# A change to a kernel

A Trainium2 kernel in Tile. Each change is traced through the code before it is run; then its result is given, and at the end why.

## The inputs

From the reference program:

~~~python
D_MODEL = 1024
BATCH = 1
SEQ = 256
DEPTH = 2
D_MIX = D_MODEL
HEAD_DIM = 64
N_Q_HEADS = 8
N_KV_HEADS = 2
GQA_GROUP = N_Q_HEADS // N_KV_HEADS
D_ATTN = N_Q_HEADS * HEAD_DIM
D_KV = N_KV_HEADS * HEAD_DIM
WINDOW = 128
ATT_BLOCK = 128
N_BUCKETS = 32
MAX_DISTANCE = 128
D_CONV = D_MIX // 4
CONV_WIDTH = 3
D_SGU = D_MIX // 4
SGU_GROUPS = 4
SGU_GROUP_DIM = D_SGU // SGU_GROUPS
SGU_CHUNK = 128
IN_SPLITS = (D_ATTN, D_KV, D_KV, D_CONV, D_CONV, D_CONV, D_SGU, D_SGU)
D_IN = D_ATTN + 2 * D_KV + 3 * D_CONV + 2 * D_SGU
PEER_HEADS = 8
PEER_TOPK = 16
N_KEYS = 128
N_EXPERTS = N_KEYS * N_KEYS
PEER_QDIM = 256
PEER_HALF = PEER_QDIM // 2
PEER_TOKEN_BLOCK = 128
EPS = 1e-6
NEG_INF = -1e30
kernel_name = "hybrid_conv_swa_sgu_peer_adaln"
_drawn_inputs = setup_inputs
def setup_inputs(seed: int = 0) -> dict:
    key = jax.random.key(seed)
    ks = jax.random.split(key, 20)
    f32 = jnp.float32
    nrm = lambda k, shape, s: jax.random.normal(k, shape, f32) * s
    return {
        "x": nrm(ks[0], (BATCH, SEQ, D_MODEL), 1.0),
        "c": nrm(ks[1], (BATCH, D_MODEL), 1.0),
        "rel_bias": nrm(ks[2], (N_BUCKETS, N_Q_HEADS), 0.5),
        "w_ada": nrm(ks[3], (DEPTH, D_MODEL, 6 * D_MODEL), 0.5 * D_MODEL ** -0.5),
        "b_ada": nrm(ks[4], (DEPTH, 6 * D_MODEL), 0.02),
        "norm1_g": 1.0 + nrm(ks[5], (DEPTH, D_MODEL), 0.02),
        "norm2_g": 1.0 + nrm(ks[6], (DEPTH, D_MODEL), 0.02),
        "w_in": nrm(ks[7], (DEPTH, D_MODEL, D_IN), D_MODEL ** -0.5),
        "q_norm_g": 1.0 + nrm(ks[8], (DEPTH, HEAD_DIM), 0.02),
        "k_norm_g": 1.0 + nrm(ks[9], (DEPTH, HEAD_DIM), 0.02),
        "attn_sink": nrm(ks[10], (DEPTH, N_Q_HEADS), 0.5),
        "conv_w": nrm(ks[11], (DEPTH, CONV_WIDTH, D_CONV), CONV_WIDTH ** -0.5),
        "sgu_w": nrm(ks[12], (DEPTH, SGU_GROUPS, SGU_CHUNK, SGU_CHUNK), SGU_CHUNK ** -0.5),
        "sgu_b": 1.0 + nrm(ks[13], (DEPTH, SGU_GROUPS, SGU_CHUNK), 0.02),
        "out_norm_g": 1.0 + nrm(ks[14], (DEPTH, D_MIX), 0.02),
        "w_out": nrm(ks[15], (DEPTH, D_MIX, D_MODEL), D_MIX ** -0.5),
        "peer_wq": nrm(ks[16], (DEPTH, D_MODEL, PEER_HEADS * PEER_QDIM), D_MODEL ** -0.5),
        "peer_sub_keys": nrm(ks[17], (DEPTH, PEER_HEADS, 2, N_KEYS, PEER_HALF), PEER_HALF ** -0.5),
        "peer_down": nrm(ks[18], (DEPTH, N_EXPERTS, D_MODEL), D_MODEL ** -0.5),
        "peer_up": nrm(ks[19], (DEPTH, N_EXPERTS, D_MODEL), 0.5 * PEER_HEADS ** -0.5),
    }
def setup_inputs(seed=0):
    import zlib
    import numpy as np
    out = dict(_drawn_inputs(seed))
    spreads = {}
    factors = {'norm1_g': 5.384,
     'norm2_g': 8.0,
     'q_norm_g': 8.0,
     'k_norm_g': 8.0,
     'attn_sink': 8.0,
     'sgu_b': 8.0,
     'out_norm_g': 6.218}
    for name, (base, spread) in spreads.items():
        noise = np.random.default_rng([zlib.crc32(name.encode()), seed]).standard_normal(out[name].shape)
        drawn = base * np.exp(spread * noise) if base else spread * noise
        out[name] = __import__('jax').numpy.asarray(drawn.astype(out[name].dtype))
    for name, factor in factors.items():
        out[name] = (out[name] * factor).astype(out[name].dtype)
    return out
~~~

## The kernel

This version passes the check below. Parts that the changes do not touch are left out, as marked.

~~~python
from collections import deque
from contextlib import ExitStack
import concourse.bass as bass
import concourse.tile as tile
from concourse import mybir
from concourse._compat import with_exitstack
from concourse.masks import make_identity
F32 = mybir.dt.float32
F32R = mybir.dt.float32r
F16 = mybir.dt.float16
U32 = mybir.dt.uint32
AF = mybir.ActivationFunctionType
OP = mybir.AluOpType
AX = mybir.AxisListType
P = 128
DEPTH = 2
S = 256
DC = 8
D = 1024
EPS = 1e-6
GATE_SCALE = 2.0 ** 14
# ... lines 22 to 25 left out
RAW = 7
AHEAD = 300
GROUPS = ("q0", "q1", "kv", "sv", "cc", "ch", "cb", "su")
IN_ORDER = ('q0', 'q1', 'kv', 'sv', 'cc', 'ch', 'cb', 'su')
WHOLE_IN = ((0, 1, 2, 3, 4, 5, 6, 7, 8, 9, 10, 11, 12, 13, 14, 15), (0, 1))
WHOLE_PQ = (0, 1)
WHOLE_OUT = ((4, 5), ())
OUT_ORDER = ((4, 5, 1, 0, 2, 6, 7, 3), (4, 5, 0, 3, 2, 1, 6, 7))
PLAN0 = ((5, 'qk_sums'), (7, 'k_norm lg01'), (8, 'exp sm01'), (9, 'v_tok lg00 sm00'), (10, 'lg10 lg11'), (11, 'pt01 pt00 cz'), (12, 'sm11 inv0 sm10 sg'), (13, 'pt10 pt11 pv0 inv1 ao0'), (14, 'cy as0 gs4 pv1 an0'), (15, 'gn4 mix'), (16, 'ao1 as1 sqrt'), (18, 'an1'), (19, 'gs6'), (20, 'gn6'))
# ... lines 35 to 57 stand in the diff
FILL = 1.5
FILL_DOWN = (2.2, 2.1)
EARLY = (112, 116, 96, 100, 64, 68)
SUMS_AT = 5
def token_sets(n):
    out, off = [], 0
    for m in (64, 32, 16, 8):
        if n & m:
            out.append((off, m))
            off += m
    assert off == n and len(out) <= 3
    return out
@with_exitstack
def hybrid_trunk(ctx: ExitStack, tc: tile.TileContext, x_in, c_in, vec_in, w_ada, w_in, w_out, w_pq,
                 keys, down, down_rows, up, rel_bias, sgu_w, sgu_b, out):
    nc = tc.nc
    consts = ctx.enter_context(tc.tile_pool(name="consts", bufs=1))
    stream = ctx.enter_context(tc.tile_pool(name="stream", bufs=1))
    work = ctx.enter_context(tc.tile_pool(name="work", bufs=1))
    psum = ctx.enter_context(tc.tile_pool(name="psum", bufs=1, space=bass.MemoryType.PSUM))
    dram = ctx.enter_context(tc.tile_pool(name="dram", bufs=1, space=bass.MemoryType.DRAM))
# ... lines 79 to 87 left out
    nc.vector.scalar_tensor_tensor(centre, bdiag, -1.0 / 64, ident, op0=OP.mult, op1=OP.add)
# ... lines 89 to 91 left out
    iota2 = consts.tile([P, P, 2], F16, name="iota2")
    nc.gpsimd.iota(iota2, pattern=[[1, P], [0, 2]], base=0, channel_multiplier=0,
                   allow_small_or_imprecise_dtypes=True)
    iota16 = consts.tile([P, 16, 16], F16, name="iota16")
    nc.gpsimd.iota(iota16, pattern=[[1, 16], [0, 16]], base=0, channel_multiplier=0,
                   allow_small_or_imprecise_dtypes=True)
    vec = consts.tile([P, DEPTH, NVEC], F32, name="vec")
    nc.scalar.dma_start(vec, vec_in)
    arena = consts.tile([P, 128, S], F32, name="arena")
    flat = arena.rearrange("p a b -> p (a b)")
    picks = consts.tile([P, S // 4, 2, 4], F16, name="picks")
    parts = consts.tile([P, 2, S], F32, name="parts")
    chosen = consts.tile([P, 2, P], F32, name="chosen")
    pairs = consts.tile([P, 2, S - min(DENSE)], F32, name="pairs")
    fold = [consts.tile([P, S - t], F32, name=f"fold{n}") for n, t in enumerate(DENSE)]
    for n, t in enumerate(DENSE):
# ... lines 108 to 113 stand in the diff
        for s in shape:
            n *= s
        v = flat[:, at:at + n]
        if len(shape) == 2:
            v = v.rearrange("p (a b) -> p a b", b=shape[1])
        elif len(shape) == 3:
            v = v.rearrange("p (a b c) -> p a b c", b=shape[1], c=shape[2])
        return v
# ... lines 122 to 145 left out
    R_ON = [region(at * S, D).bitcast(F16).rearrange("p (k c) -> p k c", k=4) for at in (112, 116)]
    assert max(DENSE) * P <= 88 * S
    R_HX = region(88 * S, DC, S)
    SLOTS_OPEN = [region(at * S, D) for at in (96, 104)]
    SLOTS_UP = [region(at * S, D) for at in (88, 92, 112, 116)]
# ... lines 151 to 153 left out
    R_OH = region(104 * S, 4, S).rearrange("p a b -> p (a b)").bitcast(F16).rearrange(
        "p (h i k) -> p h i k", h=8, i=16)
    R_TE = region(64 * S, 16, S).rearrange("p a b -> p (a b)").bitcast(F16).rearrange(
# ... lines 157 to 161 left out
    jobs = deque()
    ready = deque()
    raws = {}
    cact = region(123 * S, 4, S).rearrange("p a b -> p (a b)")
    nc.sync.dma_start(cact, bass.AP(tensor=c_in.tensor, offset=c_in.offset, ap=[[0, P], [1, D]]))
    nc.sync.dma_start(X, x_in)
    nc.scalar.activation(cact, cact, AF.Silu)
    class Src:
# ... lines 170 to 174 left out
        aside = 0
# ... lines 176 to 179 left out
    def dma_ahead(upto):
        while Src.loaded < min(upto, len(Src.seq)):
            kind, src, raw = Src.seq[Src.loaded]
            if kind == "aside":
                raw = stream.tile([P, D], F32, name="aside", tag=("hi", "lo")[Src.aside % 2], bufs=3)
                Src.aside += 1
            elif kind != "early":
                raw = stream.tile([P, D], F32, name="raw", tag="raw", bufs=RAW)
            if kind == "second":
                Src.later.append((Src.loaded, raw, src))
            else:
                nc.sync.dma_start(raw, src)
            raws[Src.loaded] = raw
            Src.loaded += 1
    fills = deque(), deque()
    def run_fill(budget):
        Src.credit = min(budget, Src.credit + budget)
        while (fills[0] or fills[1]) and Src.credit > 0:
# ... lines 198 to 225 stand in the diff
        n = 8
        if layer == 0 and col < G1:
            n = 1
        ada_end(layer, col, n)
    def ada_end(layer, col, n):
        if (col + 1) % n == 0:
            lo = col + 1 - n
            m = mods[layer][:, lo:lo + n]
            nc.vector.tensor_add(m, m, vec[:, layer, V_ADA + lo:V_ADA + lo + n])
            if lo // 8 in (SC1 // 8, SC2 // 8):
                at = lo % 8 + (V_N1 if lo // 8 == SC1 // 8 else V_N2)
                nc.vector.scalar_tensor_tensor(m, m, 1.0, vec[:, layer, at:at + n], op0=OP.add, op1=OP.mult)
    def load_more(k):
        while Src.loaded < min([len(Src.seq)] + Src.limits) and (Src.ring[Src.loaded + 1] == Src.ring[Src.loaded]
                                             or Src.ring[Src.loaded] <= Src.ring[k + 1] + RAW - 2):
            dma_ahead(Src.loaded + 1)
    def cast_step(late=None):
# ... lines 243 to 246 left out
        while Src.later and Src.ring[Src.later[0][0]] <= Src.ring[k + 1] - 1 + RAW - QUEUE_LAG:
            nc.scalar.dma_start(*Src.later.pop(0)[1:])
        kind, _, arg = Src.seq[k]
        raw = raws.pop(k)
        Src.cast += 1
        if kind == "aside":
            Src.asides.append((k, lambda: ada_chunk(arg[0], arg[1], raw)))
        elif kind == "ada":
            ada_chunk(arg[0], arg[1], raw)
        elif kind in ("whole", "early", "second"):
            ready.append((raw, None))
        else:
            hi = stream.tile([P, D], F32R, name="hi", tag="hi", bufs=3)
            lo = stream.tile([P, D], F32R, name="lo", tag="lo", bufs=3)
            def low():
                if arg is None:
                    nc.vector.tensor_sub(lo, raw, hi.bitcast(F32))
                else:
                    nc.vector.scalar_tensor_tensor(lo, raw, arg, hi.bitcast(F32), op0=OP.mult,
                                                   op1=OP.subtract)
            with tc.high_priority(offset=AHEAD):
                if arg is None:
                    nc.scalar.copy(hi, raw)
                else:
                    nc.scalar.activation(hi, raw, AF.Copy, scale=arg)
                if late is None:
                    low()
                else:
                    late.append(low)
            ready.append((hi, lo))
        load_more(k)
        return True
    def run_aside(least=4):
        if Src.asides and Src.asides[0][0] <= Src.cast - least:
            Src.asides.popleft()[1]()
    def run_late(late):
        while late:
            late.pop(0)()
    def next_chunk(ahead=2, late=None):
        while len(ready) < 1 + ahead and cast_step(late):
            pass
        return ready.popleft()
    mods = [consts.tile([P, 48], F32, name=f"mod{i}") for i in range(DEPTH)]
    def ada(layer, groups, kind="ada"):
        return [(kind, w_ada[layer, p], (layer, p)) for g in groups for p in range(8 * g, 8 * g + 8)]
    def mix(a, b, first=0, last=None):
        last = len(a) if last is None else last
        o, used = list(a[:first]), 0
        for n, t in enumerate(a[first:]):
            o.append(t)
            want = min(len(b), len(b) * (n + 1) // max(1, last - first))
            o += b[used:want]
            used = want
        return o + b[used:]
    def mats(src, layer, n, kind="mat"):
        return [(kind, src[layer, p], None) for p in range(n)]
    seq = []
    for layer in range(DEPTH):
        body = [("whole" if n in WHOLE_IN[layer] else "mat", w_in[layer, n], None) for n in range(16)]
        tail = [("whole" if k in WHOLE_OUT[layer] else "mat", w_out[layer, k], vec[:, layer, V_OG + k:V_OG + k + 1])
                for k in OUT_ORDER[layer]]
        if layer == 0:
            first = []
            for d in range(DC):
                first += [("ada", w_ada[0, o + d], (0, o + d)) for o in (SC1, SH1)]
            head = [("early", b[1], region(at * S, 4, S).rearrange("p a b -> p (a b)"))
                    for b, at in zip(body, EARLY)]
# ... lines 314 to 326 stand in the diff
            un = mix(un, aside[len(ASIDES_AT[layer]):], *ASIDES_UP)
        Src.starts.append(len(seq))
        seq += dn + un
    Src.seq = seq
    for t in seq:
        Src.ring.append(Src.ring[-1] + was if Src.ring else 0)
        was = t[0] not in ("early", "aside")
    Src.ring.append(Src.ring[-1] + was)
    dma_ahead(RAW)
    def products(dst, w, cols, k, start, stop, **kw):
        hi, lo = w
        if lo is None:
# ... lines 339 to 343 left out
    def part(w, whole, d):
        return (whole[:, d, :],) if w[1] is None else (hh[:, 0, d, :S], hh[:, 1, d, :S])
# ... lines 346 to 349 left out
    def bank(tag, bufs):
        return psum.tile([P, 512], F32, name=tag, tag=tag, bufs=bufs)
# ... lines 352 to 355 left out
        ps = bank("g", 2)
# ... lines 357 to 361 left out
        nc.scalar.activation(spare, after, func, scale=0.0, bias=eps)
    def updates(acc, mod, g):
        return [lambda d=d: nc.vector.scalar_tensor_tensor(
            X[:, d, :], acc[d // 2][:, (d % 2) * S:(d % 2 + 1) * S], mod[:, g + d:g + d + 1], X[:, d, :],
            op0=OP.mult, op1=OP.add) for d in range(DC)]
# ... lines 367 to 370 left out
    def inv_rms(ss):
        r = work.tile([P, 2], F32, name="rn", tag="rn", bufs=2)
        rstd(r, ss[:, :2], D)
        return spread(r)[:, :S]
    def scaled(dst, mod, sc, sh, rs, d):
        nc.vector.scalar_tensor_tensor(R_H[:, d, :], X[:, d, :], mod[:, sc + d:sc + d + 1], rs,
                                       op0=OP.mult, op1=OP.mult)
        nc.scalar.activation(dst, R_H[:, d, :], AF.Identity, bias=mod[:, sh + d:sh + d + 1])
    def first_norm():
# ... lines 380 to 386 left out
        scaled(R_HF[:, 0, :], mods[0], SC1, SH1, rs, 0)
        return [lambda d=d: (cast_step(), cast_step(), scaled(R_HF[:, d, :], mods[0], SC1, SH1, rs, d)) if d else None
                for d in range(DC)]
    def bridge(layer, sc, sh, update, late):
        mod = mods[layer]
        w = [next_chunk(ahead=0)[0] for _ in range(2)]
        ps = [bank("ch", 2) for _ in range(2)]
        ss = bank("g", 2)
        nc.scalar.copy(R_U[:, :, S], mod[:, sh:sh + DC])
# ... lines 396 to 408 left out
        for d in range(DC):
            nc.scalar.activation(R_U[:, d, :S], X[:, d, :], AF.Copy, scale=mod[:, sc + d:sc + d + 1])
# ... lines 411 to 421 left out
        r = work.tile([P, 2], F32, name="rn", tag="rn", bufs=2)
        rstd(r, ss[:, :2], D)
# ... lines 424 to 427 left out
        shift = work.tile([P, 2], F32, name="shift", tag="shift", bufs=2)
        y = R_M[:, 1:3, :]
        def outputs():
            nc.scalar.copy(R_M[:, 3, :], rs)
            for j in range(2):
                nc.scalar.copy(shift[:, j:j + 1], ps[j][:, S:S + 1])
# ... lines 434 to 439 left out
        def low(d):
            nc.vector.scalar_tensor_tensor(hh[:, 1, d, :S], R_H[:, d, :], mod[:, sh + d:sh + d + 1],
                                           hh[:, 0, d, :S].bitcast(F32), op0=OP.add, op1=OP.subtract)
# ... lines 443 to 460 left out
    def first_chunks(ps, steps):
        n = 2 * len(ps)
        w = [next_chunk(ahead=0) for _ in range(n)]
        for d in range(DC):
            steps[d]()
# ... lines 466 to 468 left out
    def tables(layer, after=None):
        if after is not None:
            for r in (R_BIAS, R_SW, R_SB):
                nc.scalar.copy(r[:, 0, 0:1], after)
# ... lines 473 to 477 left out
    def tables_rest(layer):
# ... lines 479 to 481 left out
        qg = work.tile([P, 1], F32, name="qg", tag="qg", bufs=1)
        nc.vector.tensor_scalar(qg, vec[:, layer, V_QG:V_QG + 1], 0.125, None, op0=OP.mult)
        return qg
    def other_form(layer):
        if layer == 0 and len(WHOLE_IN[0]) < 16:
            for d in range(0, DC, 2):
                nc.scalar.copy(hh[:, 0, d:d + 2, :S], R_HF[:, d:d + 2, :])
                nc.vector.tensor_sub(hh[:, 1, d:d + 2, :S], R_HF[:, d:d + 2, :], hh[:, 0, d:d + 2, :S].bitcast(F32))
    def mixing(layer, qg, update=None, late=None):
# ... lines 491 to 497 left out
        def evac(n, ps):
            pair = GROUPS.index(IN_ORDER[n])
# ... lines 500 to 510 left out
        def qk_sums():
            ss = bank("g", 2)
            for b in range(2):
                for c in range(5):
                    at = (b * 4 + c) * 2 if c < 4 else 16 + 2 * b
# ... lines 516 to 535 left out
        def logits(b, kv):
# ... lines 537 to 539 left out
            for c0 in range(0, 4, per):
# ... lines 541 to 545 left out
                for c in range(c0, c0 + per):
                    h, at = 4 * kv + c, (b * 4 + c) * 2 + kv
# ... lines 548 to 550 left out
        def softmax(b, kv):
# ... lines 552 to 554 left out
            nc.vector.tensor_scalar(m[:, 1, hs], m[:, 0, hs], -1.0, None, op0=OP.mult)
            nc.vector.tensor_sub(m[:, 2, hs], sink[:, hs], m[:, 0, hs])
            for h in range(4 * kv, 4 * kv + 4):
                nc.scalar.activation(ls[b][:, h, :], ls[b][:, h, :], AF.Exp, bias=m[:, 1, h:h + 1],
                                     accum_out=m[:, 3, h:h + 1])
# ... lines 560 to 562 left out
        def p_trans(b, kv):
            for sb in range(b + 1):
# ... lines 565 to 568 left out
                at = kv if b == 0 else 2 + 2 * sb + kv
                nc.scalar.copy(R_PT[:, at, :], ps)
        pvs = {}
        def pv(b, kv):
# ... lines 573 to 575 left out
            for sb in range(b + 1):
                at = kv if b == 0 else 2 + 2 * sb + kv
                nc.tensor.matmul(pvs[b][rows, :], R_VT[:, sb, rows], R_PT[:, at, :], start=(sb == 0),
                                 stop=(sb == b))
        def inv_sum(b):
            nc.scalar.copy(R_RX.rearrange("p c (k i) -> p c k i", k=2),
# ... lines 582 to 586 left out
            nc.scalar.copy(R_RB[:, b, :], ps)
# ... lines 588 to 593 left out
        def attn_sums(b):
# ... lines 595 to 598 left out
            r = work.tile([P, 1], F32, name="ra", tag="ra", bufs=2)
            rstd(r, ps[:, 0:1], 512)
            return r
        def whole_norm(chunks, t, r):
            for c in chunks:
                nc.vector.scalar_tensor_tensor(R_M[:, c, t], R_Y[:, c, t], vec[:, layer, V_OG + c:V_OG + c + 1],
                                               r, op0=OP.mult, op1=OP.mult)
        def attn_norm(b, r):
# ... lines 607 to 613 left out
            for c in range(0, 4, 4 // n):
# ... lines 615 to 617 left out
                nc.scalar.copy(hh[:, 0, cs, t], R_YS[:, cs, t])
                nc.vector.tensor_sub(hh[:, 1, cs, t], R_YS[:, cs, t], hh[:, 0, cs, t].bitcast(F32))
        def sgu_norm():
            ps = bank("g", 2)
            for b in range(2):
                for c in range(2):
                    at = (2 * b + c) * P
                    nc.tensor.matmul(ps[:, at:at + P], R_P[:, 6 + c, b * P:(b + 1) * P], centre,
                                     start=True, stop=True)
            st = work.tile([P, 8], F32, name="st", tag="st", bufs=1)
# ... lines 628 to 633 left out
        def sgu_mix():
            ps = bank("g", 2)
            for c in range(2):
                for b in range(2):
                    at = (2 * c + b) * P
                    for g in range(2):
                        rows = slice(64 * g, 64 * g + 64)
                        nc.tensor.matmul(ps[rows, at:at + P],
# ... lines 642 to 647 left out
        def conv_z():
            nc.vector.tensor_mul(R_Z[:, :, 2:], R_P[:, 8:10, :], R_P[:, 10:12, :])
            for c in range(2):
                wv = lambda j: vec[:, layer, V_CONV + 3 * c + j:V_CONV + 3 * c + j + 1]
                nc.vector.tensor_scalar(R_CV[:, c, :], R_Z[:, c, 0:S], wv(0), None, op0=OP.mult)
                for j in (1, 2):
                    nc.vector.scalar_tensor_tensor(R_CV[:, c, :], R_Z[:, c, j:j + S], wv(j), R_CV[:, c, :],
                                                   op0=OP.mult, op1=OP.add)
        def conv_y():
            nc.vector.tensor_mul(R_Y[:, 4:6, :], R_CV, R_P[:, 12:14, :])
        def group_sums(a):
# ... lines 659 to 664 left out
            r = work.tile([P, 2], F32, name="rg", tag="rg", bufs=2)
            rstd(r, ps[:, :2], 256)
            return r
        def group_norm(a, r):
# ... lines 669 to 674 left out
            nc.scalar.copy(hh[:, 0, cs, :S], R_YS[:, cs, :])
            nc.vector.tensor_sub(hh[:, 1, cs, :S], R_YS[:, cs, :], hh[:, 0, cs, :S].bitcast(F32))
        bufs = {}
        def chunk(n):
            if n % 2 == 0:
                bufs[n // 2] = bank("ch", 2)
            chunk_mm(bufs[n // 2][:, (n % 2) * S:(n % 2 + 1) * S], next_chunk())
# ... lines 682 to 684 left out
        tasks = {
            "qk_sums": qk_sums, "v_tok": v_tok, "k_norm": k_norm, "sg": sgu_norm, "mix": sgu_mix,
# ... lines 687 to 701 left out
        plan = {at: names.split() for at, names in (PLAN0, PLAN1)[layer]}
        def run_tasks(at):
            for name in plan.get(at, ()):
                tasks[name]()
        if layer == 0:
# ... lines 707 to 710 left out
            for n, ps in enumerate(pss):
                evac(n, ps)
        else:
            first = 4
            outputs, second_pair = bridge(layer, SC1, SH1, update, late)
            ps = bank("acc", 4)
            second_pair(ps)
            first_q(*outputs())
# ... lines 719 to 728 stand in the diff
                    evac(n // 2, bufs[n // 2])
            run_tasks(n)
        run_tasks(16)
        acc = [bank("acc", 4) for _ in range(4)]
        late = []
# ... lines 734 to 741 stand in the diff
                manual.enter_context(tc.manual_schedule())
                w = next_chunk()
                cast_step()
                cast_step(late)
            for d in range(DC):
                products(acc[d // 2][:, (d % 2) * S:(d % 2 + 1) * S], w, slice(d * P, (d + 1) * P),
# ... lines 748 to 752 left out
    def retrieval(layer, update, late):
        known.clear()
        T = DENSE[layer]
# ... lines 756 to 764 left out
            for s, v, ix, scr in items:
                nc.vector.max_index(out=ix[:, 8:], in_max=v[:, 8:], in_values=scr)
        def top_keys(b, hps):
            top16([(R_S[:, b, hp, :], R_TS[:, b, hp * 16:(hp + 1) * 16],
                    R_TI[:, b, hp * 16:(hp + 1) * 16].bitcast(U32), R_SCR[:, hp % 2, :P]) for hp in hps])
        best = R_PK[:, 0, :]
# ... lines 771 to 776 stand in the diff
            t = R_TI[:, b, h * 32:(h + 1) * 32].bitcast(U32).rearrange("p (j i) -> p j i", j=2)
            nc.gpsimd.tensor_copy(R_TE[:, b, h], t[:, :, :, None].to_broadcast([P, 2, 16, 16]))
        narrowed = region(99 * S, P).bitcast(F16).rearrange("p (h j i) -> p h j i", h=8, j=2)
        def narrow():
            nc.vector.tensor_copy(narrowed.rearrange("p h j i -> p (h j i)"), R_TI[:, 0].bitcast(U32))
        def cand(b):
# ... lines 783 to 793 left out
        def ranks():
            p, u = pos.bitcast(U32), tmp[:, 0, :]
            nc.vector.tensor_scalar(u.bitcast(U32), p, 3, None, op0=OP.logical_shift_right)
            nc.vector.tensor_copy(tmp[:, 1, :], p)
            nc.vector.tensor_copy(u, u.bitcast(U32))
            p = tmp[:, 1, :]
            nc.vector.tensor_scalar(u, u, 1.0, 0.0, op0=OP.subtract, op1=OP.max)
            nc.vector.scalar_tensor_tensor(u, p, 64.0, u, op0=OP.subtract, op1=OP.max)
            nc.vector.tensor_copy(rank[:, 0], u)
            g = tmp[:, 2, :]
            nc.vector.tensor_scalar(g, p, 15.5, -8.0, op0=OP.is_gt, op1=OP.mult)
            nc.vector.scalar_tensor_tensor(u, u, 1.0, g, op0=OP.add, op1=OP.mult)
# ... lines 806 to 811 left out
        def times(b, j):
            index = R_TE[:, 1, :, j] if b else narrowed[:, :, j, :, None].to_broadcast([P, 8, 16, 16])
            nc.vector.tensor_tensor(R_OH, R_OH, index, op=OP.mult)
# ... lines 815 to 828 left out
        def choose():
            nc.vector.scalar_tensor_tensor(chosen[:, 0, :], sel[:, 1, :], float(P), sel[:, 0, :], op0=OP.mult,
                                           op1=OP.add)
            nc.vector.tensor_copy(chosen[:, 1, :], sel[:, 2, :])
        def to_picks(b):
            ps = bank("g", 2)
            for j in range(3):
                nc.tensor.transpose(ps[:, j * P:(j + 1) * P], sel[:, j, :], ident)
# ... lines 837 to 849 stand in the diff
                for j in range(2):
                    hp = 2 * pair + j
                    at = (2 * b + j) * P
                    nc.tensor.matmul(ps[:, at:at + P], R_QT[:, hp, b * P:(b + 1) * P],
                                     R_KEYS[:, hp, :], start=True, stop=True)
            nc.scalar.copy(R_S[:, :, 2 * pair:2 * pair + 2, :].rearrange("p b h n -> p b (h n)"),
                           ps.rearrange("p (b n) -> p b n", b=2))
            for b in range(2):
                fills[b].append((2.45, lambda b=b: top_keys(b, (2 * pair, 2 * pair + 1))))
        outputs, second_pair = bridge(layer, SC2, SH2, update, late)
        ps = bank("acc", 4)
        second_pair(ps)
        y, shift = outputs()
        for i in range(2):
            nc.scalar.activation(R_QT[:, i, :], y[:, i, :], AF.Identity, bias=shift[:, i:i + 1])
        nc.gpsimd.dma_start(x_dram, X.rearrange("p a b -> p (a b)"))
        shifts = mods[layer][:, SH2:SH2 + DC]
        preload(AF.Gelu, R_H[:, DC - 1, 0:1])
        manual.close()
# ... lines 869 to 880 stand in the diff
                    chunk_mm(ps[:, j * S:(j + 1) * S], next_chunk())
                    run_fill(FILL)
            nc.scalar.copy(R_QT[:, 2 * pair:2 * pair + 2, :].rearrange("p a b -> p (a b)"), ps)
            scores(pair - 1)
        def rest():
            scores(7)
            Src.limits.pop(0)
            for b in (1, 0):
                fill = fills[b]
                if b == 1:
                    for h in range(8):
                        fill.append((0.0, lambda h=h: expand(1, h)))
                else:
                    fill.append((0.3, narrow))
                if b == 1:
                    fill.append((0.0, lambda: Src.limits.clear()))
                fill.append((0.95, lambda b=b: cand(b)))
                for h in (0, 4):
                    fill.append((3.8, lambda h=h: top_cand(range(h, h + 4))))
                fill.append((0.3, exponents))
                fill.append((2.0, ranks))
                for j in range(2):
                    fill.append((1.2, lambda j=j: match(j)))
                    fill.append((1.2 if b else 2.2, lambda b=b, j=j: times(b, j)))
                    fill.append((1.6, lambda j=j: total(j)))
                fill.append((0.7, gate))
                if b == 1:
                    fill.append((0.2, choose))
                fill.append((0.5, lambda b=b: known.append(lambda: to_picks(b))))
        return rest
    def experts(layer, rest):
        T = DENSE[layer]
        TS = S - T
        SETS = token_sets(TS)
        NG = T // 4
        acts = flat[:, :P * T].rearrange("p (i t) -> p i t", t=T)
        R_WHERE, R_DOTS = (region(127 * S, 2, TS)[:, n, :] for n in range(2))
        onehots = {}
        spots = work.tile([P, 4, D], F32, name="spots", tag="hh", bufs=1)
        R_DX = R_SUM = [spots[:, n, :] for n in range(len(SETS))]
        R_DROW = spots[:, 3, :]
        beyond = [region(at * S, D) for at in (80, 84) if at * S >= P * T]
        passing = []
        free = deque([spots[:, n, :] for n in range(len(SETS), 3)] + [region(108 * S, D)] + beyond)
        held = {}
        known_to = [0]
        retired = []
        def release(row):
            if not any(row is r for r in retired):
                free.append(row)
        def dot_rows():
            for half in range(2):
                ps = bank("g", 2)
                for d in range(4):
                    nc.tensor.transpose(ps[:TS, d * P:(d + 1) * P], R_HX[:, 4 * half + d, T:], ident)
                nc.scalar.copy(R_DROW[:TS, half * 512:(half + 1) * 512], ps[:TS, :])
        def dot_spread(s):
            off, n = SETS[s]
            for h in range(P // n):
                nc.gpsimd.dma_start(R_DX[s][h * n:(h + 1) * n, :], R_DROW[off:off + n, :])
        def spread_picks(s):
            off, n = SETS[s]
# ... lines 943 to 948 stand in the diff
                                    float(layer * P * P), None, op0=OP.add)
        def fetch():
            while free and len(held) < min(2 * TS, known_to[0]):
                n = len(held)
                k = n % TS
                held[n] = free.popleft()
                nc.gpsimd.indirect_dma_start(
                    out=held[n], out_offset=None, in_=rows if n >= TS else down_rows[:, :],
                    in_offset=bass.IndirectOffsetOnAxis(ap=R_WHERE[:, k:k + 1].bitcast(U32), axis=0))
        def which(k):
            s = [off <= k < off + n for off, n in SETS].index(True)
            return s, k == SETS[s][0]
        def dot(k):
            row = held[k]
            nc.vector.scalar_tensor_tensor(row, row, 1.0, R_DX[which(k)[0]], op0=OP.mult, op1=OP.mult,
                                           accum_out=R_DOTS[:, k:k + 1])
            release(row)
            fetch()
        def dot_acts(lo, hi):
            nc.scalar.activation(R_DOTS[:, lo:hi], R_DOTS[:, lo:hi], AF.Gelu)
            nc.vector.tensor_mul(R_DOTS[:, lo:hi], R_DOTS[:, lo:hi], pairs[:, 1, lo:hi])
        def add_row(k):
            row, w = held[TS + k], R_DOTS[:, k:k + 1]
            s, first = which(k)
            if first:
                nc.vector.tensor_scalar(R_SUM[s], row, w, None, op0=OP.mult)
            else:
                nc.vector.scalar_tensor_tensor(R_SUM[s], row, w, R_SUM[s], op0=OP.mult, op1=OP.add)
            free.append(row)
            fetch()
# ... lines 979 to 984 left out
        def factors(g):
# ... lines 986 to 990 left out
            for i in range(2):
                nc.scalar.activation(og[0][:, 0, i, :], oh[:, 0, i, :], AF.Copy,
                                     scale=parts[:, 0, t + i:t + i + 1])
                nc.scalar.activation(og[1][:, 0, i, :], oh[:, 0, i, :], AF.Copy,
                                     scale=parts[:, 1, t + i:t + i + 1])
                nc.scalar.activation(og[0][:, 1, i, :], oh[:, 1, i, :], AF.Copy,
                                     scale=parts[:, 0, t + 2 + i:t + 3 + i])
                nc.scalar.activation(og[1][:, 1, i, :], oh[:, 1, i, :], AF.Copy,
                                     scale=parts[:, 1, t + 2 + i:t + 3 + i])
            onehots[g] = on, og
        def gate_mm(g):
            on, og = onehots.pop(g)
# ... lines 1003 to 1009 left out
        def gate_use(g, ps, done):
            v = ps.rearrange("p (t i) -> p i t", t=4)
            a = acts[:, :, 4 * g:4 * g + 4]
            if done < 128:
                nc.scalar.activation(a[:, done:], v[:, done:], AF.Copy, scale=1.0 / GATE_SCALE)
            if done:
                nc.vector.scalar_tensor_tensor(a[:, :done], a[:, :done], 1.0 / GATE_SCALE, v[:, :done],
                                               op0=OP.mult, op1=OP.mult)
        def gelu(pair, ps, tdone):
            i = 2 * pair
            v = ps.rearrange("p (i t) -> p i t", i=2)
            if tdone < T:
                nc.scalar.activation(acts[:, i:i + 2, tdone:], v[:, :, tdone:T], AF.Gelu)
            if tdone:
                tmp = region(120 * S + pair % 2 * 2 * T, 2, T)
                nc.scalar.activation(tmp[:, :, :tdone], v[:, :, :tdone], AF.Gelu)
                return tmp
            return None
        def act_use(pair, tmp, tdone):
            if tmp is not None:
                i = 2 * pair
                a = acts[:, i:i + 2, :tdone]
                nc.vector.tensor_mul(a, a, tmp[:, :, :tdone])
        rows = up.rearrange("l j i c -> (l j i) c")
        def combine(layer, late, dotted):
            qg = None
            jobs = [(0, k) for k in range(dotted, TS)] + [(1, k) for k in range(TS)]
# ... lines 1037 to 1039 left out
            def add(i, d, u):
                nc.tensor.matmul(acc[d // 2][:, (d % 2) * S:(d % 2) * S + T], u[:, d * P:(d + 1) * P], acts[:, i, :],
                                 start=i == 0 and d % 2 == 0, stop=i == 127, skip_group_check=True)
            def folds(d):
                for s, (off, n) in enumerate(SETS):
                    at = (d % 2) * S + T + off
                    nc.tensor.matmul(acc[d // 2][:, at:at + n], R_SUM[s][:, d * P:(d + 1) * P], fold[layer][:, off:off + n],
                                     start=False, stop=True, skip_group_check=True)
            free.extend(SLOTS_UP)
            fetch()
            for i in range(128):
                u = next_chunk()[0]
                while added < min(len(jobs), -(-len(jobs) * (i - F_FIRST + 1) // (F_LAST - F_FIRST))):
                    kind, k = jobs[added]
                    (add_row if kind else dot)(k)
                    added += 1
                    if not kind and k == TS - 1:
                        dot_acts(dotted, TS)
                run_aside()
                if i == 126:
                    while Src.asides:
                        run_aside(1)
                if i == 127 and layer + 1 < DEPTH:
                    cast_step()
                    cast_step(late)
                if i >= 128 - HELD:
                    last.append((i, u))
# ... lines 1067 to 1069 left out
                if i == 120 and layer + 1 < DEPTH:
                    preload(AF.Sqrt, acts[:, i, 0:1])
                if i == 64 * S // T + 5:
                    nc.sync.dma_start(X.rearrange("p a b -> p (a b)"), x_dram)
                if i == 56 * S // T + 4 and layer + 1 < DEPTH:
                    others = tables(layer + 1)
                if i == 124 and layer + 1 < DEPTH:
# ... lines 1077 to 1079 left out
                        folds(d)
            for d in range(DC):
                for i, u in last:
                    add(i, d, u)
            return updates(acc, mods[layer], G2), qg
        manual.enter_context(tc.manual_schedule())
        begin = None
# ... lines 1087 to 1092 stand in the diff
        make = False
        compared = []
        waiting = []
        pend = deque()
        start = None
        for i in range(128):
            pair, j = divmod(i, 2)
            if j == 0:
                ps = bank("ch", 2)
            chunk_mm(ps[:, j * S:(j + 1) * S], next_chunk(), T, R_HX)
            while waiting:
                g, gp = waiting.pop(0)
                gate_use(g, gp, 2 * pair)
                gdone = g + 1
            if j == 1:
                tdone = 4 * gdone
                pend.append((pair, gelu(pair, ps, tdone), tdone))
                if len(pend) > 1:
                    act_use(*pend.popleft())
            while compared:
                factors(compared.pop(0))
            if make and made < NG:
                compare(made)
                compared.append(made)
# ... lines 1117 to 1127 stand in the diff
                known_at.append((i + PICKS_LAG, known.pop()))
# ... lines 1129 to 1136 stand in the diff
                for g in range(2):
                    compare(g)
                    compared.append(g)
                made = 2
                sent = 0
                free.extend(SLOTS_OPEN)
            elif start is not None and i >= start + FLUSH:
                want = min(NG, -(-NG * (i - FLUSH + 1 - start) // (G_LAST - FLUSH - start)))
                if want < NG and i % 2:
                    want = sent
                while sent < want and not waiting:
                    waiting.append((sent, gate_mm(sent)))
                    sent += 1
                    make = True
            if not retired and begin is not None and len(fills[0]) <= RETIRE:
                retired.extend(passing)
                for row in [row for row in free if any(row is r for r in passing)]:
                    free.remove(row)
            n = i - AHEAD_FIRST
            if 0 <= n < len(AHEAD_AT) and AHEAD_AT[n] >= 28:
                assert not retired
                free.append(region(AHEAD_AT[n] * S, D))
                if AHEAD_AT[n] != KEPT:
# ... lines 1160 to 1173 stand in the diff
                    known_to[0] = 2 * TS
# ... lines 1175 to 1181 stand in the diff
                    assert not left or i < start + FLUSH - 1 or max(left) < due
                while dotted < min(TS, int(due), len(held)):
                    dot(dotted)
                    dotted += 1
                    if dotted == TS:
                        dot_acts(0, TS)
            if start is not None and i % 4 == 3:
                run_aside()
        while pend:
            act_use(*pend.popleft())
        while waiting:
            g, gp = waiting.pop(0)
            gate_use(g, gp, 128)
        assert made == sent == NG
        if dotted < TS:
# ... lines 1197 to 1200 left out
    def split_halves():
        return work.tile([P, 2, DC, S], F32R, name="hh", tag="hh", bufs=1)
    manual = ExitStack()
    update, late, qg = None, None, None
    for layer in range(DEPTH):
# ... lines 1206 to 1209 left out
    for d in range(DC):
        update[d]()
        if d in OUT_AT:
            at = max([0] + [n + 1 for n in OUT_AT if n < d])
            nc.sync.dma_start(out[:, at:d + 1, :], X[:, at:d + 1, :])
    manual.close()
def _t5_buckets():
# ... lines 1217 to 1219 left out
    return np.where(n < 16, n, np.minimum(large, 31))
def kernel(**inputs):
# ... lines 1222 to 1226 left out
    L = DEPTH
# ... lines 1228 to 1234 left out
    groups = dict(zip(GROUPS, (q_perm[:256], q_perm[256:], np.arange(512, 768), sv, cc, ch, cb, su)))
    in_perm = np.concatenate([groups[g] for g in IN_ORDER])
    def tiles(w):
        k, n = w.shape[1:]
        return np.ascontiguousarray(
            w.reshape(L, DC, P, n // P, P).transpose(0, 3, 2, 1, 4)).reshape(L, n // P, P, D)
# ... lines 1241 to 1250 left out
    bias = np.where(inside[:, None, :], bias, np.float32(-1e30))
    sb = a["sgu_b"].reshape(L, 2, 2, 1, P)
    sb = np.broadcast_to(sb, (L, 2, 2, 64, P)).transpose(0, 2, 3, 1, 4).reshape(L, P, 2, P)
    arrays = {
        "x_t": a["x"][0].T.reshape(DC, P, S).transpose(1, 0, 2),
        "c": a["c"][0],
        "vec": vec,
        "w_ada": a["w_ada"].transpose(0, 2, 1).reshape(L, 48, P, D),
        "w_in": tiles(a["w_in"][:, :, in_perm]),
        "w_out": a["w_out"][:, out_perm, :].reshape(L, DC, P, D),
        "w_pq": tiles(a["peer_wq"]),
        "keys": a["peer_sub_keys"].transpose(0, 4, 1, 2, 3).reshape(L, P, 16, P),
        "down": a["peer_down"].reshape(L, P, P, DC, P).transpose(0, 2, 4, 3, 1).reshape(L, P, P, D),
        "down_rows": a["peer_down"].reshape(L, P, P, D).transpose(0, 2, 1, 3).reshape(L * P * P, D),
        "up": a["peer_up"].reshape(L, P, P, D).transpose(0, 2, 1, 3),
# ... lines 1266 to 1271 left out
    args = [nc.dram_tensor(k, v.shape, mybir.dt.from_np(v.dtype), kind="ExternalInput").ap()
            for k, v in arrays.items()]
    args.append(nc.dram_tensor("out_t", (P, DC, S), F32, kind="ExternalOutput").ap())
# ... lines 1275 to 1278 left out
    return np.ascontiguousarray(y.transpose(1, 0, 2).reshape(D, S).T)[None]
~~~

## The check

Each version is built for the chip and then run in the instruction-level simulator with its race detector on. The run must end, and the outputs must be finite and agree with the reference within bounds. A version can fail by a data race, a semaphore race, a deadlock, NaN or inf, wrong values, a read of memory that it has not written, or a refusal by the build. The simulator fills memory that was never written with NaN and refuses most reads of bytes that still belong to an earlier tile. Tile gives a tile its slot at its first write; tiles of one tag take their slots in the order in which the code first writes them, while other ready work may be reordered; a deadlock over slots is found when the kernel is built.

## Change 1, to the kernel above

~~~diff
--- before.py
+++ after.py
@@ -35,23 +35,25 @@
 PLAN1 = ((5, 'qk_sums k_norm'), (6, 'v_tok'), (7, 'lg10 exp'), (8, 'lg01 lg00 sm00'), (10, 'lg11'), (11, 'sm01 cz'), (12, 'sg'), (13, 'pt00 pt01 sm10 pv0'), (14, 'inv0 ao0 cy pt10'), (15, 'sm11 pt11 inv1 gs4 pv1 as0 ao1 gn4 mix'), (16, 'as1 an0'), (17, 'an1 sqrt'), (20, 'gs6 gn6'))
 G_LAST = 124
 OUT_AT = (3, 5, 6, 7)
-DENSE = (160, 160)
+DENSE = (168, 160)
 QUEUE_LAG = 4
 PICKS_LAG = 2
-WHERE_LAG = 4
-SETS_LAG = (0, 6, 11)
-SETS_KNOWN = 17
+LOWER_LAG = 2
+WHERE_LAG = 3
+SETS_LAG = 6
+SETS_KNOWN = 22
 D_FIRST = 8
 DOT_SLOW = 0.3
-DOT_RATE = (0.9, 0.92)
+DOT_RATE = (0.85, 0.92)
+DOT_FAST = 1.6
 RETIRE = 9
 AHEAD_AT = (8, 12, 16, 36, 40, 44, 48, 52, 56, 60, 64, 68, 100, 28, 32)
 KEPT = 100
-POOL_AT = ((0, 4), (104, 108))
 FLUSH = 6
+FIRST_LOWER = 1
 AHEAD_FIRST = 4
-ASIDES_AT = ((20,) * 6 + (60, 72), ())
-ASIDES_UP = (4, 60)
+ASIDES_AT = ((20,) * 6 + tuple(range(46, 125, 5)), (20,) * 6 + (60, 72))
+ASIDES_UP = (4, 100)
 F_FIRST = 4
 F_LAST = 124
 HELD = 2
@@ -108,6 +110,8 @@
         for off, m in token_sets(S - t):
             nc.vector.tensor_reduce(fold[n][:, off:off + m], ident.rearrange("p (g n) -> p n g", n=m), op=OP.add,
                                     axis=AX.X)
+    pair_in = [dram.tile([S - t, 2, P], F32, name=f"pair_in{n}") for n, t in enumerate(DENSE)]
+    dot_in = [dram.tile([S - t, D], F32, name=f"dot_in{n}") for n, t in enumerate(DENSE)]
     x_dram = dram.tile([P, DC * S], F32, name="x_dram")
     def region(at, *shape):
         n = 1
@@ -198,28 +202,6 @@
             cost, fn = (fills[1] or fills[0]).popleft()
             fn()
             Src.credit -= cost
-    def pool_ada(layer, groups, buffers, shared=0):
-        jobs = [8 * g + p for g in groups for p in range(8)]
-        bufs = [region(at * S, D) for at in buffers]
-        def load(n):
-            if n < len(jobs):
-                nc.gpsimd.dma_start(bufs[n % len(bufs)], w_ada[layer, jobs[n]])
-        def step(n):
-            if n == 0:
-                for m in range(len(bufs)):
-                    load(m)
-            raw, col = bufs[n % len(bufs)], jobs[n]
-            if n % 2 < shared:
-                nc.vector.scalar_tensor_tensor(raw, raw, 1.0, cact, op0=OP.mult, op1=OP.mult,
-                                               accum_out=mods[layer][:, col:col + 1])
-            else:
-                nc.gpsimd.tensor_tensor(raw, raw, cact, op=OP.mult)
-                nc.scalar.activation(raw, raw, AF.Copy, accum_out=mods[layer][:, col:col + 1])
-            load(n + len(bufs))
-        def finish():
-            for g in groups:
-                ada_end(layer, 8 * g + 7, 8)
-        return [lambda n=n: step(n) for n in range(len(jobs))], finish
     def ada_chunk(layer, col, raw):
         nc.vector.scalar_tensor_tensor(raw, raw, 1.0, cact, op0=OP.mult, op1=OP.mult,
                                             accum_out=mods[layer][:, col:col + 1])
@@ -314,13 +296,13 @@
             n = len(head)
             body = head + body[n:]
             body = first[:2] + body[:n] + first[2:] + mix(body[n:], ada(0, [2, 3, 4]))
-        body += tail
+        body += mix(tail[:6], ada(0, [5])) + tail[6:] if layer == 0 else tail
         seq += body + [("whole" if n in WHOLE_PQ else "mat", w_pq[layer, n], None) for n in range(16)]
         dn, un = ([t if n % 2 else ("second", *t[1:]) for n, t in enumerate(mats(w, layer, 128, "whole"))]
                   for w in (down, up))
         for n, at in enumerate(AHEAD_AT):
             dn[AHEAD_FIRST + n] = ("early", dn[AHEAD_FIRST + n][1], region(at * S, D))
-        aside = ada(0, [5], "aside") + ada(1, [2], "aside")
+        aside = ada(1, [0, 1, 2, 3, 4] if layer + 1 < DEPTH else [5], "aside")
         for n, at in reversed(tuple(enumerate(ASIDES_AT[layer]))):
             dn.insert(at, aside[n])
         if layer + 1 < DEPTH:
@@ -719,10 +701,7 @@
             manual.close()
             evac(1, ps)
         other_form(layer)
-        steps, finish = pool_ada(1, [3, 4], POOL_AT[1], 1) if layer else ([], None)
         for n in range(2, 16):
-            for step in steps[len(steps) * (n - 2) // 14:len(steps) * (n - 1) // 14]:
-                step()
             if n >= first:
                 chunk(n)
                 if n % 2 == 1:
@@ -734,8 +713,6 @@
         for n, k in enumerate(OUT_ORDER[layer]):
             if n == 4:
                 nc.gpsimd.dma_start(R_KEYS, keys[layer])
-                if finish is not None:
-                    finish()
             if n < 7:
                 w = next_chunk()
             else:
@@ -771,6 +748,7 @@
         pos = R_PK[:, 1, :]
         rank = R_PK[:, 2, :].bitcast(F16).rearrange("p (j n) -> p j n", j=2)
         tmp = R_PK[:, 3:6, :]
+        R_HIGH = region(110 * S, P).bitcast(F16).rearrange("p (b t) -> p b t", b=2)
         sel = R_PK[:, 6:9, :]
         red = R_PK[:, 9, :]
         def expand(b, h):
@@ -837,13 +815,13 @@
             t = slice(b * P, (b + 1) * P)
             at = picks[:, b * P // 4:(b + 1) * P // 4]
             g = ps[:, 2 * P:3 * P]
-            high = tmp[:, 0, :].bitcast(F16)[:, :P]
+            high = R_HIGH[:, b, :]
             nc.scalar.activation(high, g, AF.Copy, scale=GATE_SCALE)
             nc.scalar.copy(parts[:, 0, t], high)
             nc.scalar.copy(at[:, :, 1, :], ps[:, P:2 * P].rearrange("p (g t) -> p g t", t=4))
-            nc.vector.tensor_copy(at[:, :, 0, :], ps[:, 0:P].rearrange("p (g t) -> p g t", t=4))
-            nc.vector.scalar_tensor_tensor(parts[:, 1, t], g, GATE_SCALE, high,
-                                           op0=OP.mult, op1=OP.subtract)
+            nc.scalar.copy(at[:, :, 0, :], ps[:, 0:P].rearrange("p (g t) -> p g t", t=4))
+            return lambda: nc.vector.scalar_tensor_tensor(parts[:, 1, t], g, GATE_SCALE, high, op0=OP.mult,
+                                                          op1=OP.subtract)
         def scores(pair):
             ps = bank("g", 2)
             for b in range(2):
@@ -869,12 +847,7 @@
         for d in range(DC):
             nc.scalar.activation(R_HX[:, d, :], R_H[:, d, :], AF.Identity, bias=shifts[:, d:d + 1])
         Src.limits = [Src.starts[layer] + AHEAD_FIRST + n for n in (10, 13)]
-        steps, finish = pool_ada(1, [0, 1] if layer == 0 else [5], POOL_AT[0])
         for pair in range(1, 8):
-            for step in steps[len(steps) * (pair - 1) // 7:len(steps) * pair // 7]:
-                step()
-            if pair == 7:
-                finish()
             if pair > 1:
                 ps = bank("ch", 2)
                 for j in range(2):
@@ -943,6 +916,17 @@
             for h in range(P // n):
                 nc.gpsimd.dma_start(pairs[h * n:(h + 1) * n, :, off:off + n],
                                     chosen[T - P + off:T - P + off + n, :, h * n:(h + 1) * n])
+        def spread_rest():
+            nc.gpsimd.dma_start(pair_in[layer], chosen[T - P:, :, :])
+            nc.gpsimd.dma_start(dot_in[layer], R_DROW[:TS, :])
+            for s in range(1, len(SETS)):
+                off, n = SETS[s]
+                for c in range(2):
+                    src = pair_in[layer][off:off + n, c, :].rearrange("t (h k) -> h t k", k=n)
+                    nc.gpsimd.dma_start(pairs[:, c, off:off + n], src)
+                src = dot_in[layer][off:off + n, :]
+                src = bass.AP(tensor=src.tensor, offset=src.offset, ap=[[0, P // n]] + list(src.ap))
+                nc.gpsimd.dma_start(R_DX[s], src)
         def where(s):
             off, n = SETS[s]
             nc.vector.tensor_scalar(R_WHERE[:, off:off + n].bitcast(U32), pairs[:, 0, off:off + n],
@@ -1087,6 +1071,7 @@
         dotted = 0
         due = 0.0
         known_at = []
+        lower = []
         shown = 0
         gdone = 0
         made = 0
@@ -1117,11 +1102,17 @@
                 made += 1
             make = False
             if i == 0:
+                for n in range(min(FIRST_LOWER, len(fills[0]))):
+                    fills[0].popleft()[1]()
                 rest()
             if i == 2:
                 dot_rows()
             if i == 4:
                 dot_spread(0)
+            if begin is not None and i == begin + WHERE_LAG:
+                where(0)
+                known_to[0] = SETS[0][1]
+                fetch()
             if start is None:
                 run_fill(FILL_DOWN[layer] if begin is None else FILL_DOWN[layer] - 1.2 * DOT_SLOW)
             if known:
@@ -1129,8 +1120,10 @@
                 if begin is None:
                     begin = i
                     spread_picks(0)
+            while lower and lower[0][0] <= i:
+                lower.pop(0)[1]()
             while known_at and known_at[0][0] <= i:
-                known_at.pop(0)[1]()
+                lower.append((i + LOWER_LAG, known_at.pop(0)[1]()))
                 shown += 1
             if start is None and shown == 2:
                 start = i + 1
@@ -1160,14 +1153,8 @@
                     passing.append(free[-1])
                 fetch()
             if begin is not None:
-                if i == begin + WHERE_LAG:
-                    where(0)
-                    known_to[0] = SETS[0][1]
-                    fetch()
-                for s in range(1, len(SETS)):
-                    if i == begin + SETS_LAG[s]:
-                        spread_picks(s)
-                        dot_spread(s)
+                if i == begin + SETS_LAG:
+                    spread_rest()
                 if i == begin + SETS_KNOWN:
                     for s in range(1, len(SETS)):
                         where(s)
@@ -1175,7 +1162,7 @@
                     free.append(R_DROW)
                     fetch()
                 if i >= begin + D_FIRST:
-                    due += DOT_SLOW if start is None else DOT_RATE[layer]
+                    due += DOT_RATE[layer] if start is not None else DOT_SLOW if fills[0] else DOT_FAST
                 if start is not None and i < start + FLUSH:
                     left = [k for k in held if k >= dotted and any(held[k] is r for r in passing)]
                     due = max(due, min(max(left) + 1, dotted + 2) if left else 0)
~~~

### Trace

1. The diff in order.
- Constants: `DENSE` (168, 160), `LOWER_LAG = 2`, `WHERE_LAG` 4→3, scalar `SETS_LAG = 6`, `SETS_KNOWN = 22`, dot rates, `FIRST_LOWER`, longer `ASIDES_AT`, `ASIDES_UP`; `POOL_AT` goes.
- DRAM tiles `pair_in`, `dot_in`, one per layer.
- `pool_ada` and its callers (arena 0, 4, 104, 108) go. Its columns move into `ada(0, [5])` in the tail and into the asides (tags hi/lo).
- `R_HIGH` at `110 * S` replaces `tmp[:, 0, :]` for `high`. `to_picks` returns its last vector instruction as a lambda.
- `spread_rest` goes through DRAM for sets 1 and up.
- The main loop: `where(0)` moves up, `lower` holds the lambdas, and `spread_rest` runs at begin+6.

2. Shapes for `DENSE[0] = 168`. `max(DENSE) * P` = 21504, under 88*256 = 22528, so the assert holds. `TS` = 88, and `token_sets(88)` gives (0,64), (64,16), (80,8): three sets, offset 88, legal. `NG` = 42. `R_WHERE` and `R_DOTS` take 2*88 = 176 columns of the 256 at 127. `pairs` has 96 columns. `acts` ends at 21504 = 84*S, so `beyond` is only region 84 in layer 0. `fold0` shrinks. Closed.

3. Adaptive columns. Layer 1 needs groups 0 to 5. Layer 0 supplies `ada(1, [0, 1, 2, 3, 4])` = 40 asides. `ASIDES_AT[0]` has 6 + 16 = 22 entries (46 to 121 by 5), leaving 18 for `un`. Layer 1 has 8 asides for 8 places. Group 5 of layer 0 is mixed into six tail entries. Every column has a writer, and `ada_end` with n = 8 runs once per group. Closed.

4. Do the aside slots lock? Tags hi and lo have 3 slots each, so six asides fit, and the seventh sits at list place 46. With about seven raws ahead of the cast, and `next_chunk` casting two chunks ahead, its load is written near i = 37. `run_aside` starts at the first i % 4 == 3 after `start`.
The fills left after the query phase are roughly 60 units at 2.2, then 1.84, per trip. That puts `start` in the thirties. The margin is thin and several driving lines are left out. No cycle is shown, and none is excluded.

5. `spread_rest`. `pair_in[0]` is [88, 2, 128], and `chosen[40:]` has 88 rows: equal. For set (64,16) the source `"t (h k) -> h t k"` is 8 x 16 x 16 and the destination is `pairs[:, c, 64:80]`, 128 x 16. Partition h*16+t receives token t, pick h*16+k, the same placement as `spread_picks`. The destination's partitions come from dim 0 alone.
The dot source repeats with step 0 on the read side. The Trainium skill's DMA page allows a source to repeat. Counts agree, but the ranks differ (3 against 2), and whether the builder accepts that is not printed. Tile orders the write of `dot_in` before its reads if the hand-built AP keeps the tensor, which it does through `tensor=src.tensor`. A modest risk remains.

6. `R_HIGH`. `region(110 * S, P)` is flat columns 28160 to 28288. As F16 that is 256 elements, and b = 1 takes the second 128, flat 28224 to 28288. Question: does anything else use that space meanwhile?
`free = deque([spots[:, n, :] for n in range(len(SETS), 3)] + [region(108 * S, D)] + beyond)`. The second part covers 27648 to 28672, so R_HIGH lies wholly inside this gather row, at its columns 512 to 640.

7. When are they used? `for b in (1, 0)` and `(fills[1] or fills[0])` make b = 1 known first. Let that trip be B.
- i = B: `begin = i`, `spread_picks(0)`, and `known_at` gets B + 2.
- i = B+2: `lower.append((i + LOWER_LAG, known_at.pop(0)[1]()))` runs `to_picks(1)`. The scalar copy writes `high`, `parts[:, 0, t]` reads it, and the lambda is due at B+4.
- i = B+3: `where(0)`, `known_to[0] = SETS[0][1]` = 64, `fetch()`.
- i = B+4: the lambda reads `high` into `parts[:, 1, t]`.

8. What does `fetch()` take at B+3? Before it `known_to[0]` is 0, so no earlier call popped anything. Rows from `AHEAD_AT` are appended at the back. In layer 0 `range(3, 3)` is empty, so `held[0] = free.popleft()` is region 108. In layer 1 spots[2] is first and region 108 second, with the same outcome. The indirect DMA writes the whole [P, D] row, R_HIGH included.

9. Can ordering save the value? The DMA is written before the lambda, under `manual_schedule`. Dependencies follow the order of the code: the DMA waits for the earlier readers and writer of R_HIGH, and the lambda then waits for the DMA. That is ordered, so no race is reported. The bytes belong to the same `arena` tile and were written, so no stale-tile refusal arises either. The lambda simply reads gathered weights as fp16. The old code finished with `high` at B+2 and kept it in `tmp`, outside this exchange.

10. What values come out? The row holds fp32 entries of `down_rows`. Each entry read as two fp16 halves gives a high half near one and a low half of essentially random mantissa bits. A random fp16 pattern has exponent 31 (inf or NaN) one time in 32.
Tokens 128 to 167 are dense in layer 0, so 40 of the columns matter, half of them low halves: 20 * 128 / 32 = about 80 non-finite values in `parts[:, 1, 128:168]`.
`factors` uses them as `scale=parts[:, 1, ...]` on one-hots. Inf times zero is NaN and NaN times anything is NaN. The gate matmuls sum over all partitions, so those tokens' `acts` turn NaN and then X does.

11. The reverse direction. `to_picks(0)` later writes `R_HIGH[:, 0]`, flat 28160 to 28224, inside region 108 while a row may be held there. That could spoil a dot product as well. It comes second.

12. Remaining places. `high` is SBUF, `g` is PSUM and the output is SBUF, so the vector instruction has one PSUM input: legal. The `g` bank stays held for two trips. Gate matmuls begin only at `start + FLUSH`, so two buffers suffice on the printed lines. Moving `where(0)` to B+3 still follows `spread_picks(0)`, and Tile waits on that DMA.

13. Ranking. The overwrite of `high` by the first gather is certain on every schedule, since 3 < 2 + 2 and region 108 is among the first rows taken. Slot deadlock (step 4) and a refusal of the DMA shapes (step 5) are only possible. The forecast is that the build and ordering hold and that NaN appears from the clobbered low parts of the gates; finite wrong values are the nearest alternative.

Verdict before the run: it produces NaN or inf (chance of passing: 5 in 100).

### Result

The version produced NaN or inf.

~~~text
NonfiniteError: arena_91 has 262 nan elements, 1.59912109375%
~~~

## Trying a fix

Steps 6 to 10 found it. The 262 NaN elements are 1.59912109375% of 16384, the 128 by 128 fp16 view `R_HIGH[:, b, :]` in `arena`. The repair must keep `high` outside gather rows until the lambda, step 11 included; `parts` can hold it.

~~~diff
--- before.py
+++ after.py
@@ -749,5 +749,4 @@
         rank = R_PK[:, 2, :].bitcast(F16).rearrange("p (j n) -> p j n", j=2)
         tmp = R_PK[:, 3:6, :]
-        R_HIGH = region(110 * S, P).bitcast(F16).rearrange("p (b t) -> p b t", b=2)
         sel = R_PK[:, 6:9, :]
         red = R_PK[:, 9, :]
@@ -816,10 +815,10 @@
             at = picks[:, b * P // 4:(b + 1) * P // 4]
             g = ps[:, 2 * P:3 * P]
-            high = R_HIGH[:, b, :]
+            high = parts[:, 1, t].bitcast(F16)[:, :P]
             nc.scalar.activation(high, g, AF.Copy, scale=GATE_SCALE)
             nc.scalar.copy(parts[:, 0, t], high)
             nc.scalar.copy(at[:, :, 1, :], ps[:, P:2 * P].rearrange("p (g t) -> p g t", t=4))
             nc.scalar.copy(at[:, :, 0, :], ps[:, 0:P].rearrange("p (g t) -> p g t", t=4))
-            return lambda: nc.vector.scalar_tensor_tensor(parts[:, 1, t], g, GATE_SCALE, high, op0=OP.mult,
+            return lambda: nc.vector.scalar_tensor_tensor(parts[:, 1, t], g, GATE_SCALE, parts[:, 0, t], op0=OP.mult,
                                                           op1=OP.subtract)
         def scores(pair):
@@ -1128,4 +1127,6 @@
             if start is None and shown == 2:
                 start = i + 1
+                while lower:
+                    lower.pop(0)[1]()
                 for g in range(2):
                     compare(g)
~~~

`parts[:, 0, t]` keeps the rounded value outside `arena`; `parts[:, 1, t]` is scratch until its final write, so no space is added. A hidden second fault is closed too: `factors(0)` and `factors(1)` come one trip after `shown == 2`, the lambda two, so `lower` is emptied before `compare`. Left are the narrowing bitcast and later uses of the DRAM tiles, which the failed run had not necessarily reached; success is likely. Chance of passing: 80 in 100.

The patched version passed the check.

The pass bears out that the rounded value, which the lambda now reads from `parts[:, 0, t]` and no longer from `high`, stays intact until that deferred read; it was not run on a chip. This cures the fault. The added `while lower` loop follows from the printed trip order, though the operands of `factors` are partly left out, and no run tested it alone. It gives up the deferral by `LOWER_LAG` for `to_picks(0)`; for `to_picks(1)` the deferral stays.

## Why change 1 failed

Rule, from the code: a value kept for a later read must not lie in a row that `free` hands out between its write and that read. Before the change `to_picks` finished with `high` in one call, in `tmp`, so no gather came between. Tile orders the gather before the deferred read, so there is no race, only wrong bytes. A chip would be harmed, as the code itself orders the overwrite first (not run).

The trace in hindsight. The forecast was right, and for the real cause. Steps 6 to 9 decided it and hold.

Step 1 is wrong on a side point: `pool_ada` computed only groups of layer 1, and these go into the asides. `ada(0, [5])` was already among the asides before the change and moves from there into the tail. The verdict does not rest on this.

Step 10's "about 80 non-finite values" counts only the low halves in the 40 dense columns. The checker stopped earlier, at the read of all 128 columns, where 64 low halves on 128 partitions give 8192/32 = 256, near the reported count.

The build doubts of steps 4 and 5 (aside slots, ranks of the DRAM copies) are settled for the build and simulator, since the patched version keeps those lines and passes. Step 4 rested on left-out lines. Step 11's overwrite, `to_picks(0)` writing into a held row 108, is absent from the patched version, which has no `R_HIGH`.

The trace did not follow the second lambda against its reader: `compare` is called in the trip of `to_picks(0)`, and `factors` in the next, before the lambda is due. No run showed this separately.

To carry over. When a change defers the read of a scratch value, check its address range against every row the buffer pool can hold or hand out between its write and the deferred read, counting trips and the order inside the trip. Check likewise that whatever uses the deferred result still comes after it. Ordering by the scheduler keeps the race detector quiet but does not keep the value.
